# A change to a kernel

A Trainium2 kernel in Tile for eight cores. Each change is traced through the code before it is run; then its result is given, and at the end why.

## The inputs

From the reference program:

~~~python
D_MODEL = 1024
BATCH = 1
SEQ = 1024
DEPTH = 1
GRID_W = 64
CTX_LEN = 256
RET_HEADS = 4
RET_DK = D_MODEL // RET_HEADS
RET_DV = 2 * RET_DK
RET_CHUNK = 128
DIFF_DH = 64
DIFF_HEADS = D_MODEL // (2 * DIFF_DH)
DIFF_BLOCK = 128
D_FF = ((8 * D_MODEL // 3 + 127) // 128) * 128
CONV_W = 3
ROPE_BASE = 10000.0
LN_EPS = 1e-5
RET_Q = RET_HEADS * RET_DK
RET_V = RET_HEADS * RET_DV
DIFF_QK = DIFF_HEADS * 2 * DIFF_DH
DIFF_V = DIFF_HEADS * 2 * DIFF_DH
IN_SIZES = (RET_Q, RET_Q, RET_V, RET_V, DIFF_QK, DIFF_QK, DIFF_V, D_MODEL, D_MODEL)
N_IN = 2 * RET_Q + 2 * RET_V + 2 * DIFF_QK + DIFF_V + 2 * D_MODEL
kernel_name = 'hybrid_retention_diffattn_dit_layer'
_drawn_inputs = setup_float32
def setup_float32(seed: int = 0) -> dict:
    key = jax.random.key(0)
    ks = jax.random.split(key, 24)
    L, D = DEPTH, D_MODEL
    beta = (8.0 * DEPTH) ** -0.25
    def nrm(k, shape, scale):
        return scale * jax.random.normal(k, shape, jnp.float32)
    gamma0 = 1.0 - 2.0 ** (-5.0 - np.arange(RET_HEADS, dtype=np.float32))
    logit0 = jnp.asarray(np.log(gamma0 / (1.0 - gamma0)), jnp.float32)
    return {
        'x': nrm(ks[0], (BATCH, SEQ, D), 1.0),
        'c': nrm(ks[1], (BATCH, D), 1.0),
        'ctx': nrm(ks[2], (BATCH, CTX_LEN, D), 1.0),
        'c_ctx': nrm(ks[3], (D,), 1.0),
        'ln_in_g': 1.0 + nrm(ks[4], (D,), 0.02),
        'ln_in_b': nrm(ks[5], (D,), 0.02),
        'w_mod': nrm(ks[6], (L, D, 6 * D), 0.5 * D ** -0.5),
        'b_mod': nrm(ks[7], (L, 6 * D), 0.02),
        'w_in': nrm(ks[8], (L, D, N_IN), D ** -0.5),
        'b_gate': nrm(ks[9], (L, 2 * D), 0.02),
        'ret_decay_logit': logit0 + nrm(ks[10], (L, 2, RET_HEADS), 0.1),
        'diff_lambda': nrm(ks[11], (L, 4, DIFF_DH), 0.1),
        'diff_subln_g': 1.0 + nrm(ks[12], (L, 2 * DIFF_DH), 0.02),
        'w_ret_out': nrm(ks[13], (L, RET_V, D), RET_V ** -0.5),
        'w_diff_out': nrm(ks[14], (L, DIFF_V, D), DIFF_V ** -0.5),
        'w_o': nrm(ks[15], (L, D, D), beta * D ** -0.5),
        'ln1_g': 1.0 + nrm(ks[16], (L, D), 0.02),
        'ln1_b': nrm(ks[17], (L, D), 0.02),
        'w_up': nrm(ks[18], (L, D, 2 * D_FF), D ** -0.5),
        'conv_w': nrm(ks[19], (L, CONV_W, D_FF), CONV_W ** -0.5),
        'conv_b': nrm(ks[20], (L, D_FF), 0.02),
        'w_down': nrm(ks[21], (L, D_FF, D), beta * D_FF ** -0.5),
        'ln2_g': 1.0 + nrm(ks[22], (L, D), 0.02),
        'ln2_b': nrm(ks[23], (L, D), 0.02),
    }
def setup_float32(seed=0):
    import zlib
    import numpy as np
    out = dict(_drawn_inputs(seed))
    spreads = {}
    factors = {'ctx': 4.415,
     'c_ctx': 3.025,
     'ln_in_g': 2.85,
     'b_mod': 4.496,
     'b_gate': 49.618,
     'ret_decay_logit': 26.12,
     'diff_lambda': 8.0,
     'diff_subln_g': 64.0,
     'ln1_g': 7.673,
     'ln1_b': 7.745,
     'conv_b': 24.853,
     'ln2_g': 7.934,
     'ln2_b': 8.21,
     'ln_in_b': 5.235}
    for name, (base, spread) in spreads.items():
        noise = np.random.default_rng([zlib.crc32(name.encode()), seed]).standard_normal(out[name].shape)
        drawn = base * np.exp(spread * noise) if base else spread * noise
        out[name] = jnp.asarray(drawn.astype(out[name].dtype))
    for name, factor in factors.items():
        out[name] = (out[name] * factor).astype(out[name].dtype)
    return out
def setup_inputs():
    return {k: jnp.asarray(v).astype(jnp.bfloat16) for k, v in setup_float32(0).items()}
~~~

## The kernel

This version passes the check below. Parts that the changes do not touch are left out, as marked.

~~~python
import numpy as np
import ml_dtypes
from contextlib import ExitStack
import concourse.bass as bass
from concourse import mybir
BF = mybir.dt.bfloat16
F32 = mybir.dt.float32
F32R = mybir.dt.float32r
F16 = mybir.dt.float16
AF = mybir.ActivationFunctionType
OP = mybir.AluOpType
AX = mybir.AxisListType.X
EPS = 1e-5
ALPHA = 2.0 ** 0.25
GROUP = [list(range(8))]
OFF_QR, OFF_KR, OFF_VR, OFF_GR = 0, 1024, 2048, 4096
OFF_QD, OFF_KD, OFF_VD, OFF_GATE = 6144, 7168, 8192, 9216
NFF = 22
NW = 8
NW2 = 8
C_COSR, C_SINR = 0, 1024
C_WV = 2048
C_QF, C_QB = 2052, 2308
C_DP, C_DN = 2564, 3076
C_END = 3588
def input_shard_spec():
    m = ("core_a", "core_b", "hbm")
    return {"x": (None, m, None), "ctx": (None, m, None)}
def _axial(head_dim):
    half = head_dim // 2
    inv = (10000.0 ** (-(np.arange(0, half, 2, dtype=np.float32) / half))).astype(np.float32)
    row = np.repeat(np.arange(16, dtype=np.float32), 64)
    col = np.tile(np.arange(64, dtype=np.float32), 16)
    return np.concatenate([row[:, None] * inv, col[:, None] * inv], axis=-1)
def _table_r():
    t = np.zeros((128, C_END), np.float32)
    ar = _axial(256).T
    t[:, C_COSR:C_COSR + 1024] = np.cos(ar)
    t[:, C_SINR:C_SINR + 1024] = np.sin(ar)
    p = np.arange(128)
    q = np.arange(256)
    t[:, C_QF:C_QF + 256] = q + 1
    t[:, C_QB:C_QB + 256] = 256 - q
    for r in range(2):
        t[:, C_WV + r] = 255 - (r * 128 + p)
        t[:, C_WV + 2 + r] = r * 128 + p
        d = q[None, :] - (r * 128 + p)[:, None]
        t[:, C_DP + r * 256:C_DP + (r + 1) * 256] = np.maximum(d, 0)
        t[:, C_DN + r * 256:C_DN + (r + 1) * 256] = np.maximum(-d, 0)
    return t.astype(ml_dtypes.bfloat16)
def _table_d():
    ad = np.tile(_axial(64).T, (4, 1))
    return np.concatenate([np.cos(ad), np.sin(ad)], axis=1).astype(np.float16)
def _table_i():
    t = np.zeros((128, 256), np.float32)
    t[:, 0:128] = np.eye(128)
    for p in range(128):
        if p % 64 < 32:
            t[p + 32, 128 + p] = -1.0
        else:
            t[p - 32, 128 + p] = 1.0
    return t
def kernel(tc, ins, outs):
    nc = tc.nc
    out = outs[0]
    V, S, G, T, SP = nc.vector, nc.scalar, nc.gpsimd, nc.tensor, nc.sync
    pid = nc.partition_id()
    hd = pid // 2
    x, ctx = ins["x"][0], ins["ctx"][0]
    w_in = ins["w_in"][0].rearrange("(k p) n -> p k n", p=128)
    w_mod = ins["w_mod"][0].rearrange("(k p) n -> p k n", p=128)
    w_up = ins["w_up"][0].rearrange("(k p) n -> p k n", p=128)
    w_down = ins["w_down"][0].rearrange("(k p) n -> p k n", p=128)
    w_ret = ins["w_ret_out"][0].rearrange("(k p) n -> p k n", p=128)
    w_dif = ins["w_diff_out"][0].rearrange("(k p) n -> p k n", p=128)
    w_o = ins["w_o"][0].rearrange("(k p) n -> p k n", p=128)
    tab_i = nc.inline_tensor(_table_i(), name="tabi")
    tab_d = nc.inline_tensor(_table_d(), name="tabd")
    tab_r = nc.inline_tensor(_table_r(), name="tabr")
    with ExitStack() as es:
        cp = es.enter_context(tc.sbuf_pool(name="const", bufs=1))
        wp = es.enter_context(tc.sbuf_pool(name="wring", bufs=NW))
        pp = es.enter_context(tc.psum_pool(name="ps", bufs=1))
        def B(name, dt=F32):
            return pp.tile([128, 512 if dt == F32 else 1024], dt, name=name, tag="B", bufs=8)
        def W(name, dt=BF):
            return wp.tile([128, 4096 if dt in (BF, F16) else 2048], dt, name=name, tag="W")
        def const(shape, dt, name):
            return cp.tile(shape, dt, name=name)
        def kv(ap, k=8):
            return ap.rearrange("p (k n) -> p k n", k=k)
        def rows(ap):
            return ap.rearrange("(n f) -> n f", f=128)
        def sync(a, b):
            tc.add_manual_dep(a.ins, b.ins.name, mybir.DependencyInfo(mybir.DependencyClass.Sync, mybir.DependencyReason.DATA), reason="pace")
        def after(a, b):
            tc.add_manual_dep(a.ins, b.ins.name, mybir.DependencyInfo(mybir.DependencyClass.NoSync, mybir.DependencyReason.DATA), reason="order")
        chain, gate = [], []
        def ld(o_, i_, depth=2):
            d = SP.dma_start(out=o_, in_=i_)
            if len(chain) >= depth:
                sync(d, chain[-depth])
            elif gate:
                sync(d, gate[0])
            chain.append(d)
            return d
        sEarly = ExitStack()
        ep = sEarly.enter_context(tc.sbuf_pool(name="early", bufs=1))
        ap_ = sEarly.enter_context(tc.sbuf_pool(name="attn", bufs=1))
        tp = sEarly.enter_context(tc.sbuf_pool(name="tmp", bufs=2))
        def at(shape, dt, name):
            return ap_.tile(shape, dt, name=name)
        def et(shape, dt, name):
            return ep.tile(shape, dt, name=name)
        xo = W("xo")
        xown, cown = xo[:, 0:1024], xo[0:32, 1024:2048]
        SP.dma_start(out=xown, in_=x)
        SP.dma_start(out=cown, in_=ctx)
        identf = ep.tile([128, 256], F32, name="identf", tag="pt", bufs=10)
        SP.dma_start(out=identf[:], in_=tab_i[:, :])
        vecA = const([16, 128], BF, "vecA")
        S.dma_start(out=vecA[0:8, :], in_=rows(ins["c"][0]))
        S.dma_start(out=vecA[8:16, :], in_=rows(ins["c_ctx"][:]))
        lg = const([128, 2], BF, "lg")
        S.dma_start(out=lg[:], in_=ins["ret_decay_logit"][0][:, bass.ds(hd, 1)].rearrange("a b -> b a").partition_broadcast(128).rearrange("p b a -> p (b a)"))
        wm1 = kv(xo[:, 2048:4096])
        SP.dma_start(out=wm1, in_=w_mod[:, :, bass.ds(pid * 256, 256)])
        wqk = W("wqk", F16)
        wqkd = kv(wqk[:, 0:2048].bitcast(BF))
        SP.dma_start(out=wqkd[:, :, 128:256], in_=w_in[:, :, bass.ds(pid * 128 + OFF_KD, 128)])
        SP.dma_start(out=wqkd[:, :, 0:128], in_=w_in[:, :, bass.ds(pid * 128 + OFF_QD, 128)])
        vec1 = const([80, 128], BF, "vec1")
        pos1, r = {}, 0
        for nm, ap, n in [("lig", ins["ln_in_g"][:], 8),
                          ("lib", ins["ln_in_b"][:], 8), ("bmod", ins["b_mod"][0], 48),
                          ("l1g", ins["ln1_g"][0], 8), ("l1b", ins["ln1_b"][0], 8)]:
            SP.dma_start(out=vec1[r:r + n, :], in_=rows(ap))
            pos1[nm] = (r, r + n)
            r += n
        tabd = wqk[:, 2048:4096]
        ident = const([128, 128], BF, "ident")
        ident16 = const([128, 128], F16, "ident16")
        rotf = const([128, 128], F32R, "rotf")
        mod1 = const([128, 4], F32, "mod1")
        mod1r = const([128, 8, 4], F32, "mod1r")
        mod2 = const([128, 4], F32, "mod2")
        mod2r = const([128, 8, 4], F32, "mod2r")
        xT16 = const([128, 8, 128], F16, "xT16")
        cT16 = const([128, 8, 32], F16, "cT16")
        HK = [(0, 3), (3, 6), (6, 8)]
        hxt = []
        for i, (a, b) in enumerate(HK):
            w = W("hx%d" % i, F16)
            hxt.append(w[:, 0:8 * (b - a) * 128].rearrange("p (r f) -> p r f", r=8))
        hct = w[:, 2048:4096].rearrange("p (r f) -> p r f", r=8)
        mhalf = const([128, 4], F32, "mhalf")
        G.memset(mhalf[:], -0.5)
        def rsqrt(dst, src, n, scale=None, np_=128):
            tmp = const([128, n], F32, "rs_" + dst.name)
            if scale is None:
                V.tensor_scalar(out=tmp[0:np_, :], in0=src, scalar1=EPS, scalar2=None, op0=OP.add)
            else:
                V.tensor_scalar(out=tmp[0:np_, :], in0=src, scalar1=scale, scalar2=EPS, op0=OP.mult, op1=OP.add)
            return G.tensor_tensor(out=dst[0:np_, :], in0=tmp[0:np_, :], in1=mhalf[0:np_, 0:n], op=OP.pow)
        mv = const([128, 2, 2], F32, "mv")
        xrow = const([128, 1024], F16, "xrow")
        crow = ep.tile([32, 1024], F16, name="crow", tag="pt", bufs=10)
        def ln_stats(a, src, np_):
            st = const([128, 2, 6], F32, "st%d" % a)
            bn = [V.bn_stats(st[0:np_, i, :], src[:, i * 512:(i + 1) * 512]) for i in range(2)]
            aggr = V.bn_aggr(mv[0:np_, a, :], st[0:np_].rearrange("p a b -> p (a b)"))
            rs = const([128, 1], F32, "rs0_%d" % a)
            return bn, aggr, rsqrt(rs, mv[0:np_, a, 1:2], 1, np_=np_), rs
        _, aggr, powx, rsx = ln_stats(0, xown, 128)
        after(V.tensor_copy(ident16[:], identf[:, 0:128]), aggr)
        idc = V.tensor_copy(ident[:], identf[:, 0:128])
        after(idc, aggr)
        xri = V.tensor_scalar(out=xrow[:], in0=xown, scalar1=mv[:, 0, 0:1], scalar2=rsx[:], op0=OP.subtract, op1=OP.mult)
        identr = const([128, 128], F32R, "identr")
        S.copy(identr[:], identf[:, 0:128])
        S.copy(rotf[:], identf[:, 128:256])
        colA = const([128, 16], F32, "colA")
        ps = B("colps", BF)
        colT = T.transpose(ps[:, 0:16], vecA[:], ident[0:16, 0:16])
        V.tensor_copy(colA[:], ps[:, 0:16])
        cth = const([128, 16], F32, "cth")
        S.activation(cth[:], colA[:], AF.Tanh, scale=0.5)
        ch = const([128, 16], F32, "ch")
        V.tensor_scalar(out=ch[:], in0=colA[:], scalar1=0.5, scalar2=None, op0=OP.mult)
        condf = const([128, 16], F32, "condf")
        condi = V.scalar_tensor_tensor(out=condf[:], in0=cth[:], scalar=1.0, in1=ch[:], op0=OP.add, op1=OP.mult)
        after(condi, xri)
        cond = const([128, 8, 4], BF, "cond")
        V.tensor_copy(cond[:, :, 0:2].rearrange("p k s -> p s k"), condf[:].rearrange("p (s k) -> p s k", s=2))
        V.tensor_tensor(out=cond[:, :, 2:4].rearrange("p k s -> p s k"), in0=condf[:].rearrange("p (s k) -> p s k", s=2),
                        in1=cond[:, :, 0:2].rearrange("p k s -> p s k"), op=OP.subtract)
        for i, (a, b) in enumerate(HK):
            ps = B("psx%d" % i, F16)
# ... lines 199 to 208 left out
        for b in range(2):
            for k in range(8):
                m1i = T.matmul(ps[:, b * 4:b * 4 + 4], wm1[:, k, b * 128:(b + 1) * 128], cond[:, k, :], start=(k == 0), stop=(k == 7))
                after(m1i, xt)
        V.tensor_reduce(mod1[:].rearrange("p (b s) -> p b s", b=2), ps[:, 0:8].rearrange("p (b h s) -> p b s h", b=2, h=2), axis=AX, op=OP.add)
        bn, _, _, rsc = ln_stats(1, cown, 32)
        for x_ in bn:
            after(x_, xcp)
        V.tensor_scalar(out=crow[:], in0=cown, scalar1=mv[0:32, 1, 0:1], scalar2=rsc[0:32, :], op0=OP.subtract, op1=OP.mult)
# ... lines 218 to 229 left out
        V.tensor_scalar(out=la[:], in0=lgf[:], scalar1=-1.0, scalar2=None, op0=OP.mult)
        V.tensor_tensor(out=lb_[:], in0=lgf[:], in1=la[:], op=OP.min)
        after(S.activation(le[:], lb_[:], AF.Exp), xca)
        S.activation(ll[:], le[:], AF.Ln, bias=1.0)
        V.tensor_scalar(out=lm[:], in0=lgf[:], scalar1=0.0, scalar2=None, op0=OP.min)
        V.tensor_tensor(out=ld_[:], in0=lm[:], in1=ll[:], op=OP.subtract)
# ... lines 236 to 239 left out
        def c1(nm):
            return col1[:, pos1[nm][0]:pos1[nm][1]]
        hT = at([128, 8, 1024], BF, "hT")
        hcT = at([128, 8, 256], BF, "hcT")
# ... lines 244 to 246 left out
        GB = const([128, 2, 2, 8], F32, "GB")
        mdone = []
        cc0 = tc.collective(replica_groups=GROUP, shared_outs=[mod1r[:], hct] + hxt, sems=5)
        with cc0 as cc:
            incs = []
            for i, (a, b) in enumerate(HK):
                incs.append(cc.remote_dma_broadcast_einops(hxt[i], xT16[:, a:b, :].rearrange("p k t -> p (k t)"), remote_sem=cc.sems[i], repeat="R p f -> S p R f"))
                if i == 0:
                    incm = cc.remote_dma_broadcast_einops(mod1r[:], mod1[:], remote_sem=cc.sems[3], repeat="R p f -> S p R f")
            incc = cc.remote_dma_broadcast_einops(hct, cT16[:].rearrange("p k t -> p (k t)"), remote_sem=cc.sems[4], repeat="R p f -> S p R f")
            cc.wait_inc(cc.sems[3], incm, acquire=[mod1r[:]])
            m1 = mod1r[:].rearrange("p r (b s) -> p s (r b)", s=2)
            for s in range(2):
                sc = const([128, 8], F32, "sc%d" % s)
                V.scalar_tensor_tensor(out=sc[:], in0=m1[:, s, 8:16], scalar=1.0, in1=bm[:, 8:16], op0=OP.add, op1=OP.add)
                V.tensor_tensor(out=GB[:, s, 0, :], in0=c1("lig"), in1=sc[:], op=OP.mult)
                tb = const([128, 8], F32, "tb%d" % s)
                V.tensor_tensor(out=tb[:], in0=c1("lib"), in1=sc[:], op=OP.mult)
                tb2 = const([128, 8], F32, "tbb%d" % s)
                V.tensor_tensor(out=tb2[:], in0=m1[:, s, 0:8], in1=bm[:, 0:8], op=OP.add)
                V.tensor_tensor(out=GB[:, s, 1, :], in0=tb[:], in1=tb2[:], op=OP.add)
            for i, (a, b) in enumerate(HK):
                cc.wait_inc(cc.sems[i], incs[i], acquire=[hxt[i]])
                hv = hxt[i].rearrange("p r (k t) -> p r k t", t=128)
                for k in range(a, b):
                    mdone.append(V.tensor_scalar(out=hT[:, k, :].rearrange("p (r t) -> p r t", r=8), in0=hv[:, :, k - a, :], scalar1=GB[:, 0, 0, k:k + 1], scalar2=GB[:, 0, 1, k:k + 1], op0=OP.mult, op1=OP.add))
            cc.wait_inc(cc.sems[4], incc, acquire=[hct])
            hv = hct.rearrange("p r (k t) -> p r k t", t=32)
            for k in range(8):
# ... lines 276 to 278 left out
        for k in range(8):
            hownl = G.tensor_scalar(out=hown[:, k, :], in0=xT16[:, k, :], scalar1=GB[:, 0, 0, k:k + 1], scalar2=GB[:, 0, 1, k:k + 1], op0=OP.mult, op1=OP.add)
        wgt_ = W("wgr")
        wgv, tabc = kv(wgt_[:, 0:2048]), wgt_[:, 2048:4096]
        wv = W("wv")
        wvv = kv(wv[:, 0:3072])
        ld(tabd, tab_d[:, :])
        ld(wvv[:, :, 0:128], w_in[:, :, bass.ds(pid * 128 + OFF_VD, 128)])
        ld(wvv[:, :, 128:384], w_in[:, :, bass.ds(pid * 256 + OFF_VR, 256)])
        ld(wgv, w_in[:, :, bass.ds(pid * 256 + OFF_GR, 256)])
        vec2 = const([105, 128], BF, "vec2")
        pos2, r = {}, 0
        for nm, ap, n in [("bg", ins["b_gate"][0], 16), ("cb", ins["conv_b"][0], 22),
                          ("cw0", ins["conv_w"][0][0], 22), ("cw1", ins["conv_w"][0][1], 22),
                          ("cw2", ins["conv_w"][0][2], 22), ("sub", ins["diff_subln_g"][0], 1)]:
            SP.dma_start(out=vec2[r:r + n, :], in_=rows(ap))
            pos2[nm] = (r, r + n)
            r += n
        dl = const([128, 4, 64], BF, "dl")
        SP.dma_start(out=dl[:], in_=ins["diff_lambda"][0].partition_broadcast(128))
        wr = W("wr")
        wrv = kv(wr[:])
# ... lines 301 to 303 left out
        tabr = ep.tile([128, 1024], BF, name="tabr", tag="pt", bufs=10)
        tabm = ep.tile([128, 1024], BF, name="tabm", tag="pt", bufs=10)
        SP.dma_start(out=tabr[:, 0:516], in_=tab_r[:, C_WV:C_DP])
        SP.dma_start(out=tabm[:], in_=tab_r[:, C_DP:C_END])
        wgate = []
        for i in range(3):
# ... lines 310 to 313 left out
        wm2v = kv(wm2[:])
        ld(wm2v, w_mod[:, :, bass.ds(pid * 512 + 2048, 512)])
        w = W("wgate3")
        ld(kv(w[:]), w_in[:, :, OFF_GATE + 3 * 512:OFF_GATE + 4 * 512])
        wgate.append(kv(w[:]))
        def hx(k, h):
            return hT[:, k, h * 512:(h + 1) * 512]
        def hc(k):
            return hcT[:, k, :]
        def htok(k, tt):
            return hT[:, k, tt * 128:(tt + 1) * 128] if tt < 8 else hcT[:, k, (tt - 8) * 128:(tt - 7) * 128]
        late = []
        vaug = et([128, 10, 129], BF, "vaug")
# ... lines 327 to 360 left out
        def qk_mm(i, k):
            which, h = grp[i]
            T.matmul(qkps[i][:], wqkd[:, k, which * 128:(which + 1) * 128], hx(k, h), start=(k == 0), stop=(k == 7))
        rlast_ = []
        def rope_mul(i):
            which, h = grp[i]
            ab = []
            for o in range(2):
                t = tp.tile([128, 512], F32R, name="ropeab", tag="rf", bufs=4)
                V.tensor_tensor(out=t[:], in0=qkps[i][:], in1=tabd[:, o * 1024 + h * 512:o * 1024 + h * 512 + 512], op=OP.mult)
                ab.append(t)
            return ab
        def rope_dif(i, ab):
            which, h = grp[i]
            dstt = (qaug, kaug)[which]
            sl = slice(h * 512, h * 512 + 512)
            ps2 = B("rotps")
            T.matmul(ps2[:], identr[:], ab[0][:], start=True, stop=False)
            T.matmul(ps2[:], rotf[:], ab[1][:], start=False, stop=True)
            for c in range(2):
                pr = slice(c * 64, c * 64 + 64)
                rlast_.append(S.copy(dstt[c][pr, sl], ps2[pr, :]))
        for k in range(6):
            for i in range(4):
# ... lines 385 to 395 left out
        for c in range(2):
            pr = slice(c * 64, c * 64 + 64)
            S.copy(kaug[c][pr, 1024:1280], kcps[pr, 0:256])
        queue = []
        def pull(t):
            while queue and t > 0:
                c, f = queue.pop(0)
                f()
                t -= c
        def u_v(tt):
            ps = B("vps")
            for k in range(8):
                T.matmul(ps[:, 0:384], htok(k, tt), wvv[:, k, :], start=(k == 0), stop=(k == 7))
            S.copy(vaug[:, tt, 0:128], ps[:, 0:128])
            S.copy(vr[:, tt, :], ps[:, 128:384])
        tg = const([128, 16, 128], BF, "tg")
        bgh = const([128, 16], F32, "bgh")
        def u_tg(ct):
            ps = B("gtps")
            wv_ = wgate[ct // 4]
            for k in range(8):
                T.matmul(ps[:, 0:128], wv_[:, k, (ct % 4) * 128:(ct % 4 + 1) * 128], hown[:, k, :], start=(k == 0), stop=(k == 7))
            S.activation(tg[:, ct, :], ps[:, 0:128], AF.Tanh, scale=0.5, bias=bgh[:, ct:ct + 1])
        def u_gr(tt):
            ps = B("gps")
            for k in range(8):
                T.matmul(ps[:, 0:256], htok(k, tt), wgv[:, k, :], start=(k == 0), stop=(k == 7))
            th = tp.tile([128, 256], BF, name="th")
            S.activation(th[:], ps[:, 0:256], AF.Tanh, scale=0.5)
            V.scalar_tensor_tensor(out=sgA[:, tt, :], in0=th[:], scalar=1.0, in1=ps[:, 0:256], op0=OP.add, op1=OP.mult)
        rraw = {}
        def u_qr(which, h, j):
            dstt, scl = ((qT, 1.0), (kT, 1.0 / 16))[which]
            sl = slice(h * 512, h * 512 + 512)
            ps = B("qrps")
            for k in range(8):
                T.matmul(ps[:], wrv[:, k, which * 256 + j * 128:which * 256 + (j + 1) * 128], hx(k, h), start=(k == 0), stop=(k == 7))
            raw = tp.tile([128, 512], BF, name="rraw%d" % j, tag="rt", bufs=6)
            V.tensor_scalar(out=raw[:], in0=ps[:], scalar1=scl, scalar2=None, op0=OP.mult)
            rraw[j] = raw
            if j == 1:
                cos = tabc[:, C_COSR + h * 512:C_COSR + h * 512 + 512]
                sin = tabc[:, C_SINR + h * 512:C_SINR + h * 512 + 512]
                for j in range(2):
                    e = V if j == 0 else G
                    t1 = tp.tile([128, 512], BF, name="rt1%d" % j, tag="rt", bufs=6)
                    t2 = tp.tile([128, 512], BF, name="rt2%d" % j, tag="rt", bufs=6)
                    e.tensor_tensor(out=t1[:], in0=rraw[j][:], in1=cos, op=OP.mult)
                    e.tensor_tensor(out=t2[:], in0=rraw[1 - j][:], in1=sin, op=OP.mult)
                    e.tensor_tensor(out=dstt[:, j, sl], in0=t1[:], in1=t2[:], op=OP.subtract if j == 0 else OP.add)
        def u_kc(j):
            ps = B("kcps2")
            for k in range(8):
                T.matmul(ps[:, 0:256], wrv[:, k, 256 + j * 128:256 + (j + 1) * 128], hc(k), start=(k == 0), stop=(k == 7))
            S.activation(kT[:, j, 1024:1280], ps[:, 0:256], AF.Copy, scale=1.0 / 16)
        knat = at([128, 10, 256], BF, "knat")
        def u_kn(tt):
            ps = B("knps", BF)
            for j in range(2):
                T.transpose(ps[:, j * 128:(j + 1) * 128], kT[:, j, tt * 128:(tt + 1) * 128], ident[:])
            V.tensor_copy(knat[:, tt, :], ps[:, 0:256])
# ... lines 457 to 465 left out
        def c2(nm):
            return col2[:, pos2[nm][0]:pos2[nm][1]]
        lq = const([128, 2, 64], F32, "lq")
        ls = const([128, 2], F32, "ls")
# ... lines 470 to 476 left out
        def small_params():
            ps = B("colps", BF)
            T.transpose(ps[:, 0:105], vec2[:], ident[0:105, 0:105])
            V.tensor_copy(col2[:], ps[:, 0:105])
            V.tensor_scalar(out=bgh[:], in0=c2("bg"), scalar1=0.5, scalar2=None, op0=OP.mult)
            after(V.tensor_tensor(out=lq[:], in0=dl[:, 0:4:2, :], in1=dl[:, 1:4:2, :], op=OP.mult), mdone[-1])
            V.tensor_reduce(ls[:], lq[:], axis=AX, op=OP.add)
            S.activation(lex[:], ls[:], AF.Exp)
            V.tensor_tensor(out=nlam[:], in0=lex[:, 1:2], in1=lex[:, 0:1], op=OP.subtract)
            V.tensor_scalar(out=nlam[:], in0=nlam[:], scalar1=-0.2, scalar2=None, op0=OP.add)
            V.tensor_scalar(out=sub8[:], in0=c2("sub"), scalar1=0.8, scalar2=None, op0=OP.mult)
        def decays():
# ... lines 489 to 493 left out
            mk1 = tp.tile([128, 512], BF, name="mk1", tag="rt", bufs=6)
            mk2 = tp.tile([128, 512], BF, name="mk2", tag="rt", bufs=6)
# ... lines 496 to 498 left out
            for r_ in range(2):
                d_ = mk[:, r_ * 384:r_ * 384 + 128]
                after(V.tensor_tensor(out=d_, in0=d_, in1=ident[:], op=OP.add), mdone[-1])
        def mx_unit(qt):
            for j in range(2):
                pss = []
                for c in range(2):
                    pr = slice(c * 64, c * 64 + 64)
                    ps = B("mxps")
                    T.matmul(ps[:], qaug[c][pr, qt * 128:(qt + 1) * 128], kaug[c][pr, j * 512:(j + 1) * 512], start=True, stop=True)
                    pss.append(ps)
                for c in range(2):
                    V.tensor_reduce(nmx[:, c, qt, j:j + 1], pss[c][:], axis=AX, op=OP.max, negate=True)
        def mx_ctx(q0):
            pss = []
            for c in range(2):
                ps = B("mxps")
                pss.append(ps)
            for j in range(2):
                for c in range(2):
                    pr = slice(c * 64, c * 64 + 64)
                    T.matmul(pss[c][:, j * 256:(j + 1) * 256], qaug[c][pr, (q0 + j) * 128:(q0 + j + 1) * 128], kaug[c][pr, 1024:1280], start=True, stop=True)
            for c in range(2):
                V.tensor_reduce(nmx[:, c, q0:q0 + 2, 2:3], pss[c][:].rearrange("p (a b) -> p a b", a=2), axis=AX, op=OP.max, negate=True)
        def mx_fin(half, mid):
            hs = slice(half * 4, half * 4 + 4)
            for c, colp in [(0, 64), (1, 0)]:
                V.tensor_reduce(Mz[:, hs, colp:colp + 1], nmx[:, c, hs, :], axis=AX, op=OP.min)
            mid()
            ps = B("mzps", BF)
            for j in range(4):
                T.transpose(ps[:, j * 128:(j + 1) * 128], Mz[:, half * 4 + j, :], ident[:])
            sl = slice(half * 512, half * 512 + 512)
            V.tensor_copy(qaug[0][64:65, sl], ps[64:65, 0:512])
            V.tensor_copy(qaug[1][0:1, sl], ps[0:1, 0:512])
        ssq = at([128, 8], F32, "ssq")
        P = {}
        def sc_unit(half, kt):
            sl = slice(half * 512, half * 512 + 512)
            pt = ep.tile([128, 2, 512], BF, name="pt", tag="pt", bufs=10)
            for c in range(2):
                ps = B("scps")
                T.matmul(ps[:], kaug[c][:, kt * 128:(kt + 1) * 128], qaug[c][:, sl], start=True, stop=True)
                S.activation(pt[:, c, :], ps[:], AF.Exp, scale=0.125)
            P[half, kt] = pt
        osb = {}
        def pv_unit(half, j):
            qt = half * 4 + j
            if j == 0:
                osb[half] = tp.tile([128, 4, 128], F32, name="osb", bufs=1)
# ... lines 549 to 554 left out
            rc = tp.tile([128, 2], F32, name="rc")
            V.reciprocal(rc[:], pv[:, :, 128])
            rl = tp.tile([128, 1], F32, name="rl")
            V.tensor_tensor(out=rl[:], in0=rc[:, 1:2], in1=nlam[:], op=OP.mult)
            o1 = tp.tile([128, 128], F32, name="o1")
            V.tensor_scalar(out=o1[:], in0=pv[:, 1, 0:128], scalar1=rl[:], scalar2=None, op0=OP.mult)
            V.scalar_tensor_tensor(out=ob[:, j, :], in0=pv[:, 0, 0:128], scalar=rc[:, 0:1], in1=o1[:], op0=OP.mult, op1=OP.add)
            sq = tp.tile([128, 128], BF, name="sq")
            S.activation(sq[:], ob[:, j, :], AF.Square, accum_out=ssq[:, qt:qt + 1])
        rss = {}
        def o_rs(half):
            rss[half] = const([128, 4], F32, "rso%d" % half)
            rsqrt(rss[half], ssq[:, half * 4:half * 4 + 4], 4, scale=1.0 / 128)
        def o_fin(half):
            rs = rss[half]
            ps = B("otps", BF)
            for j in range(4):
                on = tp.tile([128, 128], BF, name="on")
                V.tensor_scalar(out=on[:], in0=osb[half][:, j, :], scalar1=rs[:, j:j + 1], scalar2=None, op0=OP.mult)
                T.transpose(ps[:, j * 128:(j + 1) * 128], on[:], ident[:])
            V.tensor_scalar(out=oA[:, half * 4:half * 4 + 4, :].rearrange("p a b -> p (a b)"), in0=ps[:, 0:512], scalar1=sub8[:], scalar2=None, op0=OP.mult)
        Sb = [[None] * 4 for _ in range(2)]
        S32 = [tp.tile([128, 512], F32, name="S32_%d" % s, tag="rf", bufs=4) for s in range(2)]
        def st_unit(i, s):
# ... lines 579 to 582 left out
            for r_ in range(2):
                vt = tp.tile([128, 256], BF, name="vt%d" % r_)
# ... lines 585 to 591 left out
            else:
                V.scalar_tensor_tensor(out=S32[s][:], in0=S32[s][:], scalar=gC[:, s:s + 1], in1=ps[:], op0=OP.mult, op1=OP.add)
            sb = at([128, 512], BF, "Sb%d_%d" % (s, tgt))
            S.copy(sb[:], S32[s][:])
            Sb[s][tgt] = sb
        ams, qfs = {}, {}
        def am_unit(n):
            ps = B("aps")
            for kt in range(2):
                for j in range(2):
                    T.matmul(ps[:, kt * 256:(kt + 1) * 256], kT[:, j, n * 256 + kt * 128:n * 256 + (kt + 1) * 128], qT[:, j, n * 256:(n + 1) * 256], start=(j == 0), stop=(j == 1))
            am = tp.tile([128, 512], BF, name="am", bufs=2)
            V.tensor_tensor(out=am[:], in0=ps[:], in1=mk[:], op=OP.mult)
            qf = tp.tile([128, 2, 2, 256], BF, name="qf", bufs=2)
            for s_ in range(2):
                for j in range(2):
                    V.tensor_tensor(out=qf[:, s_, j, :], in0=qT[:, j, n * 256:(n + 1) * 256], in1=qdec[:, s_, :], op=OP.mult)
            ams[n], qfs[n] = am, qf
# ... lines 610 to 627 left out
        def u_mm():
            m2 = mod2r[:].rearrange("p r b -> p (r b)")
            V.tensor_tensor(out=mm[:], in0=m2, in1=bm[:, 16:48], op=OP.add)
        def u_grow(gi, half):
            lo, sc_ = ((0, 0.5), (24, 1.0))[gi]
            ps = B("growps")
            dgs = []
            for j in range(4):
                dg = tp.tile([128, 128], BF, name="dg", bufs=2)
                V.tensor_scalar(out=dg[:], in0=ident[:], scalar1=mm[:, lo + half * 4 + j:lo + half * 4 + j + 1], scalar2=sc_, op0=OP.mult, op1=OP.mult)
                dgs.append(dg)
            for j in range(4):
                T.matmul(ps[:, j * 128:(j + 1) * 128], ones[:], dgs[j][:], start=True, stop=True)
            S.copy(growt[gi][:, half * 512:(half + 1) * 512], ps[:])
# ... lines 642 to 650 left out
        for b in range(4):
            for k in range(8):
                T.matmul(ps[:, b * 4:b * 4 + 4], wm2v[:, k, b * 128:(b + 1) * 128], cond[:, k, :], start=(k == 0), stop=(k == 7))
        V.tensor_reduce(mod2[:], ps[:, 0:16].rearrange("p (b h s) -> p b s h", b=4, h=2)[:, :, 0, :], axis=AX, op=OP.add)
        with tc.collective(replica_groups=GROUP, shared_outs=[mod2r[:]], sems=1) as cc:
            inc = cc.remote_dma_broadcast_einops(mod2r[:], mod2[:], remote_sem=cc.sems[0], repeat="R p f -> S p R f")
            cc.wait_inc(cc.sems[0], inc, acquire=[mod2r[:]])
        queue += tg_units
        for kt in range(10):
# ... lines 660 to 666 left out
        def early_pv():
            pv_unit(0, 0)
            pv_unit(0, 1)
# ... lines 670 to 703 left out
        pull(2.0)
        with tc.collective(replica_groups=GROUP, shared_outs=[oR[:], ysR[:], ysT_[:]], sems=4, stream="a2a") as cc:
            y_unit(0)
            am_unit(2)
            y_unit(1)
            o_fin(1)
            i1 = cc.remote_dma_broadcast_einops(oR[:], oA[:], remote_sem=cc.sems[0], rearrange="R p S f -> S p R f")
            am_unit(3)
            y_unit(2)
            y_unit(3)
            queue += gr_units[4:]
            i4 = cc.remote_dma_broadcast_einops(ysT_[:], ysA[:], remote_sem=cc.sems[3], rearrange="R p S f -> S p R f")
            i3 = cc.remote_dma_broadcast_einops(yR, yA[:], remote_sem=cc.sems[2], rearrange="R p S f -> S p R f")
            pull(100)
            i2 = cc.remote_dma_broadcast_einops(sgR, sgA[:], remote_sem=cc.sems[1], rearrange="R p S f -> S p R f")
            cc.wait_inc(cc.sems[0], i1, acquire=[oR[:]])
            dummy = const([128, 1], BF, "dummy")
            gate2 = G.tensor_copy(dummy[:], oR[:, 0, 0:1])
            cc.wait_inc(cc.sems[3], i4, acquire=[ysT_[:]])
            cc.wait_inc(cc.sems[2], i3, acquire=[yR])
            cc.wait_inc(cc.sems[1], i2, acquire=[sgR])
        sEarly.close()
        wp2 = es.enter_context(tc.sbuf_pool(name="wring2", bufs=1, reuse_waits="tile"))
        tk = es.enter_context(tc.sbuf_pool(name="tok", bufs=1, reuse_waits="tile"))
        order = ["E0", "E1", "E2", "E3", "E4", "E5", "E6"] + (["E7"] if NW2 == 8 else []) + ["W"] * 7 + ["E0", "E1", "W", "E2", "E3", "E4", "E5", "E6"]
        def W2(name):
            t = order.pop(0)
            if t == "W":
                return wp.tile([128, 4096], BF, name=name, tag="W")
            return wp2.tile([128, 4096], BF, name=name, tag=t)
        for i in range(2):
            w = W2("wo%d" % i)
            ld(w[:].rearrange("p (k n) -> p k n", k=4), w_o[:, i * 4:(i + 1) * 4, :])
            wo.append(w)
        def tt_(shape, dt, name, bufs=1):
            return tk.tile(shape, dt, name=name, bufs=bufs)
        rowt = {}
        def load_rows(nms):
            for nm in nms:
                ap = ins[nm][:] if nm.startswith("ln_in") else ins[nm][0]
                rowt[nm] = tt_([128, 1024], BF, "row_" + nm)
                sync(SP.dma_start(out=rowt[nm][:], in_=ap.partition_broadcast(128)), gate2)
        def upload(base, name):
            res = []
            for i in range(6):
                n = 512 if i < 5 else 256
                w = W2(name + str(i))
                wv_ = w[:, 0:8 * n].rearrange("p (k n) -> p k n", k=8)
                if name == "wupg" and i == 2:
                    gate[:] = [gate2]
                    chain.clear()
                    load_rows(["ln_in_g", "ln_in_b"])
                ld(wv_, w_up[:, :, base + i * 512:base + i * 512 + n])
                res.append(wv_)
            return res
        wgt = upload(2816, "wupg")
        GB2 = const([128, 2, 8], F32, "GB2")
        sc2 = const([128, 8], F32, "sc2c")
        V.tensor_scalar(out=sc2[:], in0=mm[:, 16:24], scalar1=1.0, scalar2=None, op0=OP.add)
        V.tensor_tensor(out=GB2[:, 0, :], in0=c1("l1g"), in1=sc2[:], op=OP.mult)
        tb3 = const([128, 8], F32, "tb3")
        V.tensor_tensor(out=tb3[:], in0=c1("l1b"), in1=sc2[:], op=OP.mult)
        V.tensor_tensor(out=GB2[:, 1, :], in0=tb3[:], in1=mm[:, 8:16], op=OP.add)
        axr = tt_([128, 1024], BF, "axr")
        V.tensor_tensor(out=axr[:], in0=xrow[:], in1=rowt["ln_in_g"][:], op=OP.mult)
        V.tensor_tensor(out=axr[:], in0=axr[:], in1=rowt["ln_in_b"][:], op=OP.add)
        V.tensor_scalar(out=axr[:], in0=axr[:], scalar1=ALPHA, scalar2=None, op0=OP.mult)
        mvy = tt_([128, 4, 2], F32, "mvy")
        for h in range(4):
            V.bn_aggr(mvy[:, h, :], ysT_[:, 2 * h:2 * h + 2, :].rearrange("p a b -> p (a b)"))
        rsy = const([128, 4], F32, "rsy")
        rsqrt(rsy, mvy[:, :, 1], 4)
        V.tensor_scalar(out=rsy[:], in0=rsy[:], scalar1=0.5, scalar2=None, op0=OP.mult)
        ysT = tt_([128, 16, 128], BF, "ysT")
        for h in range(4):
            yn = tt_([128, 512], BF, "yn", bufs=2)
            V.tensor_scalar(out=yn[:], in0=yR[:, 2 * h:2 * h + 2, :].rearrange("p a b -> p (a b)"), scalar1=mvy[:, h, 0:1], scalar2=rsy[:, h:h + 1], op0=OP.subtract, op1=OP.mult)
            ys = tt_([128, 512], BF, "ys", bufs=2)
            V.tensor_tensor(out=ys[:], in0=yn[:], in1=sgR[:, 2 * h:2 * h + 2, :].rearrange("p a b -> p (a b)"), op=OP.mult)
            ps = B("ystps", BF)
            for j in range(4):
                T.transpose(ps[:, j * 128:(j + 1) * 128], ys[:, j * 128:(j + 1) * 128], ident[:])
            S.copy(ysT[:, h * 4:h * 4 + 4, :].rearrange("p a b -> p (a b)"), ps[:, 0:512])
        z2 = tt_([128, 8, 128], BF, "z2")
        for ct in range(8):
            ps = B("ydps")
            for k in range(8):
                T.matmul(ps[:, 0:128], wdif[k // 4][:, (k % 4) * 1024 + ct * 128:(k % 4) * 1024 + (ct + 1) * 128], oR[:, k, :], start=(k == 0), stop=(k == 7))
            V.scalar_tensor_tensor(out=z2[:, ct, :], in0=tg[:, 8 + ct, :], scalar=1.0, in1=ps[:, 0:128], op0=OP.add, op1=OP.mult)
        zT = tt_([128, 8, 128], BF, "zT")
        for ct in range(8):
            ps = B("yrps")
            for k in range(16):
                T.matmul(ps[:, 0:128], wret[k // 4][:, (k % 4) * 1024 + ct * 128:(k % 4) * 1024 + (ct + 1) * 128], ysT[:, k, :], start=(k == 0), stop=(k == 15))
            z1 = tt_([128, 128], BF, "z1", bufs=2)
            V.scalar_tensor_tensor(out=z1[:], in0=tg[:, ct, :], scalar=1.0, in1=ps[:, 0:128], op0=OP.add, op1=OP.mult)
            V.tensor_tensor(out=zT[:, ct, :], in0=z1[:], in1=z2[:, ct, :], op=OP.add)
        def res_ln(ps, grow, res, name):
            r1 = tt_([128, 1024], BF, "ln_r")
            stt = tt_([128, 2, 6], F32, name + "st")
            for i in range(2):
                sl = slice(i * 512, (i + 1) * 512)
                V.tensor_tensor(out=r1[:, sl], in0=ps[i][:], in1=grow[:, sl], op=OP.mult)
                V.tensor_tensor(out=r1[:, sl], in0=r1[:, sl], in1=res[:, sl], op=OP.add)
                V.bn_stats(stt[:, i, :], r1[:, sl])
            mvv = tt_([128, 2], F32, name + "mv")
            V.bn_aggr(mvv[:], stt[:].rearrange("p a b -> p (a b)"))
            rs = const([128, 1], F32, name + "rs")
            rsqrt(rs, mvv[:, 1:2], 1)
            xh = tt_([128, 1024], BF, name + "xh")
            V.tensor_scalar(out=xh[:], in0=r1[:], scalar1=mvv[:, 0:1], scalar2=rs[:], op0=OP.subtract, op1=OP.mult)
            return xh
        ps = [B("mixps%d" % i) for i in range(2)]
        for i in range(2):
            for k in range(8):
                T.matmul(ps[i][:], zT[:, k, :], wo[k // 4][:, (k % 4) * 1024 + i * 512:(k % 4) * 1024 + (i + 1) * 512], start=(k == 0), stop=(k == 7))
        xh1 = res_ln(ps, growt[0], axr, "ln1")
        h2 = tt_([128, 8, 130], BF, "h2")
        pst = [B("h2ps%d" % i, BF) for i in range(2)]
        for k in range(8):
            T.transpose(pst[k % 2][:, k // 2 * 128:(k // 2 + 1) * 128], xh1[:, k * 128:(k + 1) * 128], ident[:])
        for k in range(8):
            src = pst[k % 2][:, k // 2 * 128:(k // 2 + 1) * 128]
            if k % 2:
                S.activation(h2[:, k, 1:129], src, AF.Identity, scale=GB2[:, 0, k:k + 1], bias=GB2[:, 1, k:k + 1])
            else:
                V.tensor_scalar(out=h2[:, k, 1:129], in0=src, scalar1=GB2[:, 0, k:k + 1], scalar2=GB2[:, 1, k:k + 1], op0=OP.mult, op1=OP.add)
        edge = tt_([128, 8, 2], BF, "edge")
        V.tensor_copy(edge[:], h2[:, :, 1:129:127])
        edges = tt_([128, 10, 16], BF, "edges")
        V.memset(edges[:], 0.0)
        with tc.collective(replica_groups=GROUP, shared_outs=[edges[:]], sems=1) as cc:
            inc = cc.remote_dma_broadcast_einops(edges[:, 1:9, :], edge[:].rearrange("p k t -> p (k t)"), remote_sem=cc.sems[0], repeat="R p f -> S p R f")
            cc.wait_inc(cc.sems[0], inc, acquire=[edges[:]])
        ev = edges[:].rearrange("p s (k t) -> p s k t", t=2)
        V.tensor_copy(h2[:, :, 0:1], ev[:, bass.ds(pid, 1), :, 1:2].rearrange("p s k t -> p (s k) t"))
        V.tensor_copy(h2[:, :, 129:130], ev[:, bass.ds(pid + 2, 1), :, 0:1].rearrange("p s k t -> p (s k) t"))
        gat = tt_([128, NFF, 128], BF, "gat")
        wut = upload(0, "wupu")
        wdn = []
        for i in range(6):
            n = 4 if i < 5 else 2
            w = W2("wdn%d" % i)
            wv_ = w[:, 0:n * 1024].rearrange("p (k n) -> p k n", k=n)
            ld(wv_, w_down[:, i * 4:i * 4 + n, :])
            wdn.append(wv_)
        load_rows(["ln1_g", "ln1_b", "ln2_g", "ln2_b"])
        ax1 = tt_([128, 1024], BF, "ax1")
        V.tensor_scalar(out=ax1[:], in0=xh1[:], scalar1=ALPHA, scalar2=None, op0=OP.mult)
        for g4 in range(6):
            n = 4 if g4 < 5 else 2
            ps = B("gaps")
            for j in range(n):
                for k in range(8):
                    T.matmul(ps[:, j * 128:(j + 1) * 128], wgt[g4][:, k, j * 128:(j + 1) * 128], h2[:, k, 1:129], start=(k == 0), stop=(k == 7))
            S.copy(gat[:, g4 * 4:g4 * 4 + n, :].rearrange("p a b -> p (a b)"), ps[:, 0:n * 128])
        act = tt_([128, NFF, 128], BF, "act")
        for g3 in range(8):
            n = 3 if g3 < 7 else 1
            ps = B("upps")
            a3 = tt_([128, 3, 128], BF, "a3", bufs=2)
            for j in range(n):
                t = g3 * 3 + j
                u = ps[:, j * 130:(j + 1) * 130]
                for k in range(8):
                    T.matmul(u, wut[t // 4][:, k, (t % 4) * 128:(t % 4 + 1) * 128], h2[:, k, :], start=(k == 0), stop=(k == 7))
            a1 = tt_([128, 3, 128], BF, "a1", bufs=3)
            a2 = a1
            for j in range(n):
                t = g3 * 3 + j
                S.activation(a1[:, j, :], ps[:, j * 130 + 1:j * 130 + 129], AF.Identity, scale=c2("cw1")[:, t:t + 1], bias=c2("cb")[:, t:t + 1])
            for j in range(n):
                t = g3 * 3 + j
                V.scalar_tensor_tensor(out=a2[:, j, :], in0=ps[:, j * 130:j * 130 + 128], scalar=c2("cw0")[:, t:t + 1], in1=a1[:, j, :], op0=OP.mult, op1=OP.add)
            for j in range(n):
                t = g3 * 3 + j
                V.scalar_tensor_tensor(out=a3[:, j, :], in0=ps[:, j * 130 + 2:j * 130 + 130], scalar=c2("cw2")[:, t:t + 1], in1=a2[:, j, :], op0=OP.mult, op1=OP.add)
            ge = tt_([128, 3, 128], BF, "ge", bufs=2)
            S.activation(ge[:, 0:n, :], a3[:, 0:n, :], AF.Gelu)
            V.tensor_tensor(out=act[:, g3 * 3:g3 * 3 + n, :], in0=ge[:, 0:n, :], in1=gat[:, g3 * 3:g3 * 3 + n, :], op=OP.mult)
        V.tensor_tensor(out=ax1[:], in0=ax1[:], in1=rowt["ln1_g"][:], op=OP.mult)
        V.tensor_scalar(out=rowt["ln1_b"][:], in0=rowt["ln1_b"][:], scalar1=ALPHA, scalar2=None, op0=OP.mult)
        V.tensor_tensor(out=ax1[:], in0=ax1[:], in1=rowt["ln1_b"][:], op=OP.add)
        ps = [B("dnps%d" % i) for i in range(2)]
        for i in range(2):
            for t in range(NFF):
                dn = T.matmul(ps[i][:], act[:, t, :], wdn[t // 4][:, t % 4, i * 512:(i + 1) * 512], start=(t == 0), stop=(t == NFF - 1))
                if i == 0 and t == NFF - 1:
                    dn0 = dn
                if i == 1 and t >= 12:
                    after(dn, dn0)
        xh2 = res_ln(ps, growt[1], ax1, "ln2")
        fin = tt_([128, 1024], BF, "fin")
        o = out[0].rearrange("(t p) d -> p t d", p=128)
        for i in range(2):
            sl = slice(i * 512, (i + 1) * 512)
            every = W2("every%d" % i)
            ev_ = every[:].rearrange("p (r f) -> p r f", r=8)
            V.tensor_tensor(out=fin[:, sl], in0=xh2[:, sl], in1=rowt["ln2_g"][:, sl], op=OP.mult)
            V.tensor_tensor(out=fin[:, sl], in0=fin[:, sl], in1=rowt["ln2_b"][:, sl], op=OP.add)
            with tc.collective(replica_groups=GROUP, shared_outs=[every[:]], sems=1) as cc:
                inc = cc.remote_dma_broadcast_einops(ev_, fin[:, sl], remote_sem=cc.sems[0], repeat="R p f -> S p R f")
                cc.wait_inc(cc.sems[0], inc, acquire=[every[:]])
            SP.dma_start(out=o[:, :, sl], in_=ev_)
~~~

## The check

Each version is built for the chip and then run in the instruction-level simulator with its race detector on. The run must end, and the outputs must be finite and agree with the reference within bounds. A version can fail by a data race, a semaphore race, a deadlock, NaN or inf, wrong values, a read of memory that it has not written, or a refusal by the build. The simulator fills memory that was never written with NaN and refuses most reads of bytes that still belong to an earlier tile. Tile gives a tile its slot at its first write; tiles of one tag take their slots in the order in which the code first writes them, while other ready work may be reordered; a deadlock over slots is found when the kernel is built.

## Change 1, to the kernel above

~~~diff
--- before.py
+++ after.py
@@ -2,6 +2,8 @@
 import ml_dtypes
 from contextlib import ExitStack
 import concourse.bass as bass
+from concourse.libnrt import get_dma_mask_from_physical, logical_to_physical_core_id
+from concourse.replica_groups import CoreAddress
 from concourse import mybir
 BF = mybir.dt.bfloat16
 F32 = mybir.dt.float32
@@ -60,6 +62,11 @@
         else:
             t[p - 32, 128 + p] = 1.0
     return t
+def _route(arm, r):
+    me = logical_to_physical_core_id(arm.logical, arm.node_id_4)
+    to = logical_to_physical_core_id(arm.logical - arm.logical % 8 + r, arm.node_id_4)
+    a = CoreAddress.from_physical(to)
+    return a.pnc, a.rid, get_dma_mask_from_physical(me, to)
 def kernel(tc, ins, outs):
     nc = tc.nc
     out = outs[0]
@@ -858,6 +865,8 @@
                     T.matmul(ps[:, j * 128:(j + 1) * 128], wgt[g4][:, k, j * 128:(j + 1) * 128], h2[:, k, 1:129], start=(k == 0), stop=(k == 7))
             S.copy(gat[:, g4 * 4:g4 * 4 + n, :].rearrange("p a b -> p (a b)"), ps[:, 0:n * 128])
         act = tt_([128, NFF, 128], BF, "act")
+        fin = tt_([128, 1024], BF, "fin")
+        every = [W2("every%d" % i) for i in range(2)]
         for g3 in range(8):
             n = 3 if g3 < 7 else 1
             ps = B("upps")
@@ -893,15 +902,22 @@
                 if i == 1 and t >= 12:
                     after(dn, dn0)
         xh2 = res_ln(ps, growt[1], ax1, "ln2")
-        fin = tt_([128, 1024], BF, "fin")
         o = out[0].rearrange("(t p) d -> p t d", p=128)
-        for i in range(2):
-            sl = slice(i * 512, (i + 1) * 512)
-            every = W2("every%d" % i)
-            ev_ = every[:].rearrange("p (r f) -> p r f", r=8)
-            V.tensor_tensor(out=fin[:, sl], in0=xh2[:, sl], in1=rowt["ln2_g"][:, sl], op=OP.mult)
-            V.tensor_tensor(out=fin[:, sl], in0=fin[:, sl], in1=rowt["ln2_b"][:, sl], op=OP.add)
-            with tc.collective(replica_groups=GROUP, shared_outs=[every[:]], sems=1) as cc:
-                inc = cc.remote_dma_broadcast_einops(ev_, fin[:, sl], remote_sem=cc.sems[0], repeat="R p f -> S p R f")
-                cc.wait_inc(cc.sems[0], inc, acquire=[every[:]])
-            SP.dma_start(out=o[:, :, sl], in_=ev_)
+        with tc.collective(replica_groups=GROUP, shared_outs=[e[:] for e in every], sems=2, stream="fin") as cc:
+            for i in range(2):
+                sl = slice(i * 512, (i + 1) * 512)
+                ev_ = every[i][:].rearrange("p (r f) -> p r f", r=8)
+                V.tensor_tensor(out=fin[:, sl], in0=xh2[:, sl], in1=rowt["ln2_g"][:, sl], op=OP.mult)
+                V.tensor_tensor(out=fin[:, sl], in0=fin[:, sl], in1=rowt["ln2_b"][:, sl], op=OP.add)
+                for arm in tc.SwitchCoreId([mybir.EngineType.Pool], n=128):
+                    rank = arm.logical % 8
+                    pnc, rid, mask = _route(arm, 0)
+                    cc.remote_dma(ev_[:, rank, :], fin[:, sl], remote_sem=cc.sems[i], pid=pnc, routing_id=rid, dma_engine_mask=mask)
+                    if rank == 0:
+                        n = 0
+                        for r in range(8):
+                            me = logical_to_physical_core_id(arm.logical + r, arm.node_id_4)
+                            to = logical_to_physical_core_id(arm.logical, arm.node_id_4)
+                            n += bin(get_dma_mask_from_physical(me, to)).count("1")
+                        cc.wait_inc(cc.sems[i], n, acquire=[every[i][:]])
+                SP.dma_start(out=o[:, :, sl], in_=ev_)
~~~

### Trace

Step 1. The hunks in order:
- Two imports: DMA mask and core id helpers, and `CoreAddress`.
- `_route(arm, r)`: returns a core number, a routing id and a DMA engine mask for the path from the arm's core to rank r.
- `fin` and both `every` tiles are requested before the `g3` loop, not after `res_ln`. Touches pool `tok`, and `order` through `W2`.
- The tail: two collectives with one semaphore each become one collective with `sems=2`, `stream="fin"`. The broadcast to all eight cores becomes one `cc.remote_dma` per core to rank 0, inside `tc.SwitchCoreId` on Pool. `cc.wait_inc` is issued only under `if rank == 0`. The store `SP.dma_start(out=o[:, :, sl], in_=ev_)` remains outside the switch.

Step 2. Which slots do the moved `W2` calls take? `order` has 8 + 7 + 8 = 23 entries. `wo` takes E0, E1; `wupg` takes E2 to E7; `wupu` takes six W; `wdn` takes W, E0, E1, W, E2, E3. The two `every` tiles therefore take E4 and E5, and E6 is left. No `W2` call lies between the old place and the new, so the pops are the same as before. E4 held `wupg2` and E5 held `wupg3`, both 8*512 = 4096 elements wide and fully loaded. Their last readers are the `gaps` matmuls for g4 = 2 and 3, which precede the new requests. A slot is given at first write in any case, so the earlier `tile()` call closes no cycle. `fin` is a single tile of its own tag, 2048 bytes per partition as before, so space does not change.

Step 3. Shapes of the remote transfer. `every[i]` is [128, 4096], and `ev_` is [128, 8, 512]. Rank 0 sends `fin[:, 0:512]` to `ev_[:, 0, :]`, rank 3 to `ev_[:, 3, :]`, rank 7 to `ev_[:, 7, :]`, which is elements 3584 to 4095. Each is [128, 512] bf16 on both sides, and the eight destinations in core 0 are disjoint. For i = 1 the source is `fin[:, 512:1024]` and the destination is the other tile. Writing that second half touches no byte that the first transfer reads.

Step 4. Can a sender overwrite core 0's E4 while `wupg2` is still being read there? `shared_outs=[e[:] for e in every]` names both tiles to the collective, as the `shared_outs` of the old collectives did, and peers wait for a collective's ready signals. Core 0's readiness then follows the release of `wupg2` and `wupg3`, whose readers finish before the down projection. The exact form for a single-destination `remote_dma` is not printed, so this stays a small residue and not a finding.

Step 5. Does the wait count match the increments? In the rank 0 arm, `n` starts at 0 and r runs over 0 to 7, `me` being core `arm.logical + r` and `to` being `arm.logical`. For rank 0 `arm.logical` is the base of its group of eight. On sender r, `_route(arm, 0)` forms `to` from `arm.logical - arm.logical % 8 + 0`, the same core, and `me` from its own logical id. The masks summed are therefore the masks used, self-send included. One increment per engine of the mask is what the code assumes. The Trainium skill's DMA page says that each participating engine's last descriptor posts a strongly ordered +1, with SWDGE posting from all 16; it does not say what a masked remote transfer posts. The sum is consistent within the code, and a different accounting cannot be read from the printed lines. `n` is also a loop width earlier, but nothing reads that value later.

Step 6. Are the two semaphores kept apart? `cc.sems[0]` serves i = 0 and `cc.sems[1]` serves i = 1, each waited on once by rank 0. No increment of one can meet the wait of the other.

Step 7. Can Pool deadlock? On core 0 Pool sends its own part, waits for all eight, then goes to i = 1. Cores 1 to 7 send i = 0 and go on without a wait. None of them needs anything from core 0 after its ready signal. The wait is met once all have sent; no cycle shows.

Step 8. What went away with the removed block? Each core formerly ran `cc.wait_inc(cc.sems[0], inc, acquire=[every[:]])`, and all eight received data: `remote_dma_broadcast_einops(ev_, ...)` wrote `ev_` on every core. Now who writes `every[i]` on core 5? The sole writer is `cc.remote_dma` to `_route(arm, 0)`, which targets rank 0 for every arm. Core 5 sends its own row to core 0 and receives nothing. Its arm skips the `if rank == 0` body, so it neither waits nor acquires `every[i]`.

Step 9. Does core 5 nonetheless read `every[i]`? `SP.dma_start(out=o[:, :, sl], in_=ev_)` lies after the `for arm` loop and under no condition on rank, so all eight cores run it. On core 5 for i = 0 it reads all 4096 elements of the E4 tile on 128 partitions. Those bytes were last written by the load of `wupg2`, an earlier tile of tag E4. For i = 1 it reads E5 with the bytes of `wupg3`. The tracer sees a writer because arms for rank 0 exist in the program, so the build need not object, but at run time seven cores take arms that put nothing there.

Step 10. Could that be harmless? Only if the stale reads on seven cores are tolerated and those cores' `out` is ignored. The check refuses most reads of bytes that still belong to an earlier tile, which is what step 9 reaches. If the read were tolerated, seven copies of `out` would hold up-projection weights; no printed line says that only core 0's copy is compared, although the design of the change rests on that. Whether `shared_outs` alone hands the bytes to the new tile is not printed either.

Step 11. Other new operands. `fin` is written by VectorE before the switch and read by a remote DMA from SBUF, which is legal. On core 0 the store follows the Pool block that acquires `every[i]`, so its own output is complete and right.

Step 12. Weighing. Slots, shapes, counts and order on core 0 hold. The fault met first is the unconditional store on cores 1 to 7 of a tile that nothing wrote there, certain on every schedule as code. The forecast is a refused read of stale bytes; wrong or non-finite outputs on those cores come next, and a pass remains possible if only core 0 is examined and the collective's claim on the tile satisfies the simulator.

Verdict before the run: it reads memory that it has not written, or goes out of bounds (chance of passing: 36 in 100).

### Result

The version read memory that it had not written, or went out of bounds.

~~~text
concourse.bass_interp.WorkerFailure: Worker process crashed during simulation: 2 (exit code 1), 3 (exit code 1), 4 (exit code 1), 5 (exit code 1), 6 (exit code 1), 7 (exit code 1), 8 (exit code 1)
Worker 2 raised RuntimeError: Attempt to read data for sbuf tensor every0_2561 (id: 335) accessed memory that's potentially conflicting with
- wupg2_1957 (line 740, id: 274)
(The other workers' errors are in this exception's `raised`, and on stderr.)
~~~

## Trying a fix

Steps 8 and 9 found it: on workers 2 to 8 the unconditional store reads `every0`, whose E4 bytes still belong to `wupg2`; worker 1, rank 0, is not listed. The store belongs inside the rank 0 arm, on Pool, the only engine that the switch names.

~~~diff
--- before.py
+++ after.py
@@ -921,3 +921,3 @@
                             n += bin(get_dma_mask_from_physical(me, to)).count("1")
                         cc.wait_inc(cc.sems[i], n, acquire=[every[i][:]])
-                SP.dma_start(out=o[:, :, sl], in_=ev_)
+                        G.dma_start(out=o[:, :, sl], in_=ev_)
~~~

Only rank 0 now reads the gathered tiles, and the store in its arm waits for that arm's count, so both halves are covered. Pool on core 0 may wait there, but its peers need only the ready signal already given. The main risk is that the outputs of cores 1 to 7 are compared as well; a wrong mask count or trouble with a DMA inside an arm could also surface. Chance of passing: 66 in 100.

The patched version passed the check.

The run confirms that the check accepts a store on rank 0 alone; the patched version was not run on a chip. The patch cures the fault and keeps the sends to rank 0. It gives up the store's place on the SP queue: on core 0 the store now waits on Pool, ahead of the i = 1 send. "on workers 2 to 8 the unconditional store reads `every0`" is shown for worker 2 only; for the others it follows likely from the code.

## Why change 1 failed

The deciding rule, which the check states, is that most reads of bytes that still belong to an earlier tile are refused, this store's included, so a tile must be written on the core whose store reads it. A wait does not help: `cc.wait_inc` only declares a count, and the join pads the arms that announce none, so the store is ordered but has no data. Before the change `remote_dma_broadcast_einops(ev_, ...)` filled all eight rows on every core.

On a chip (not run) the unrepaired store would likely copy old weights into those seven outputs, without touching core 0's rows: by the code only the checker objects, unless a consumer reads the seven.

The trace in hindsight. Step 9 decided it, and the failing run bears it out for worker 2.

Step 7 is false for the failing version: "On core 0 Pool sends its own part, waits for all eight, then goes to i = 1". `cc.wait_inc` executes nothing by default and holds no engine; later accesses of `every[i]` wait. In the patched version Pool does wait there, because the store is issued from it.

Step 8 is false in "so it neither waits": in the failing version the store after the join waits on those cores too, for a count that the join pads. Step 6 is false in the same way in "each waited on once by rank 0", though its conclusion holds.

Step 11 is loose in "the store follows the Pool block that acquires `every[i]`": on core 0 Pool does not wait for the count there, the store itself does. Its conclusion for core 0 holds.

Step 2's recount holds: 23 entries, E4 and E5 taken, E6 left. Step 9's "The tracer sees a writer because arms for rank 0 exist" was a guess.

The patched version's pass supports, for the simulator, the mask count of step 5 and the readiness of core 0's slots in step 4, since nothing there was changed. It also bears on step 10: cores 1 to 7 now store nothing to `out`, so their copies are not held to the reference. Step 10's question about `shared_outs` is answered by the failing run: on the core of worker 2 it did not hand the bytes to the new tile.

To carry over. When a broadcast to all cores becomes a send to one rank, check each read of the destination that stays outside the rank test: on the other cores, ask what writes that tile before it is read.
